# A change to a kernel

A Trainium2 kernel in raw Bass. Each change is traced through the code before it is run; then its result is given, and at the end why.

## The inputs

From the reference program:

~~~python
D_MODEL = 1024
BATCH = 1
SEQ = 512
DEPTH = 1
D_MIX = D_MODEL
D_A = D_MIX // 2
D_B = D_MIX - D_A
N_HEADS_A = 8
HEAD_DIM_A = D_A // N_HEADS_A
N_GROUPS_B = 8
GROUP_DIM_B = D_B // N_GROUPS_B
CHUNK = 128
CONV_WIDTH = 31
D_IN = 2 * D_A + 2 * D_B
D_FF = -(-8 * D_MODEL // (3 * 256)) * 256
N_MOD = 6
EPS = 1e-6
DEPTH_2 = 2
HEAD_DIM = 64
FOX_HEADS = 8
NSA_HEADS = 8
NSA_KV_GROUPS = 2
NSA_GROUP_SIZE = NSA_HEADS // NSA_KV_GROUPS
CMP_BLOCK = 32
CMP_STRIDE = 16
SLC_BLOCK = 64
N_SELECT = 16
WINDOW = 512
Q_BLOCK = 128
POOL_WINDOWS = (2, 4, 8, 16)
POOL_GROUP = D_MODEL // len(POOL_WINDOWS)
FFN_HIDDEN = -(-8 * D_MODEL // (3 * 256)) * 256
RMS_EPS = 1e-6
NEG_INF = -1e30
BIG = 1e30
N_EVEN = (DEPTH_2 + 1) // 2
N_ODD = DEPTH_2 // 2
MIX_WIDTH = (FOX_HEADS + NSA_HEADS) * HEAD_DIM
KV_DIM = NSA_KV_GROUPS * HEAD_DIM
IN_COLS = sum(IN_SIZES)
_drawn_inputs = setup_inputs
def setup_inputs(seed=0):
    out = dict(first_inputs(seed))
    for name, value in second_inputs(seed + 1).items():
        if name != "x":
            out[name + "_2"] = value
    return out
def setup_inputs(seed=0):
    import zlib
    import numpy as np
    out = dict(_drawn_inputs(seed))
    spreads = {}
    factors = {'b_in': 4.644, 'a_ln_g': 4.483, 'a_ln_b': 8.0, 'b_conv_b': 4.27, 'b_gn_b': 6.684}
    for name, (base, spread) in spreads.items():
        noise = np.random.default_rng([zlib.crc32(name.encode()), seed]).standard_normal(out[name].shape)
        drawn = base * np.exp(spread * noise) if base else spread * noise
        out[name] = __import__('jax').numpy.asarray(drawn.astype(out[name].dtype))
    for name, factor in factors.items():
        out[name] = (out[name] * factor).astype(out[name].dtype)
    return out
~~~

## The kernel

This version passes the check below. Parts that the changes do not touch are left out, as marked.

~~~python
from contextlib import ExitStack
import numpy as np
import concourse.bass as bass
from concourse import mybir
F32 = mybir.dt.float32
F32R = mybir.dt.float32r
ALU = mybir.AluOpType
ACT = mybir.ActivationFunctionType
P = 128
S = 512
D = 1024
C = D // P
TC = S // P
DA = D // 2
CA = DA // P
# ... lines 16 to 20 left out
KH = CF // 2
NH = 8
# ... lines 23 to 28 stand in the diff
          ("gn_b", 4), ("conv_b", 4), ("conv_w", 4 * TAPS), ("on_a", 4), ("on_b", 4), ("norm_g2", 64),
          ("pool_s", 8)]
COL = {}
_at = 0
for _n, _w in _SIZES:
# ... lines 34 to 44 stand in the diff
    _b += 0 if _n == "pool" else 4 * G[_n]
    _o += 8 if _n == "pool" else (2 if _n.startswith("ffo") else 4) * G[_n]
def build_program(nc, xT, vec, ada_w, w_in, w_out, ffi, ffo, ln_rows, ws, bs, att_w, att_out, bf, pe, w1, w2,
                  pool_w, f2i, f2o, outT):
    ctx = ExitStack()
    with ctx:
        def sb(name, shape, dt=F32):
            return ctx.enter_context(nc.sbuf_tensor(name, shape, dt))
        def sem(name):
            return ctx.enter_context(nc.semaphore(name))
        RAW = [sb(f"raw{i}", [P, KH * P]) for i in range(4)]
        WH = [sb(f"w_hi{i}", [P, KH * P], F32R) for i in range(2)]
        WL = [sb(f"w_lo{i}", [P, KH * P], F32R) for i in range(2)]
        X = sb("x_res", [P, C, S])
# ... lines 59 to 61 left out
        TMP2 = sb("tmp2", [P, 2, S])
        VEC = sb("vec_sb", [P, NVEC])
        MOD = sb("mod", [P, 64])
        GS = sb("gs", [P, 3, C])
        PG = sb("pool_gs", [P, C])
        CACT = sb("c_act", [P, C])
        IDN = sb("ident", [P, P])
        ONE = sb("ones", [P, P])
        STAT = sb("stat", [P, 16])
        NHALF = sb("nhalf", [P, 4])
        ACC = TMP2[:, 0, :]
# ... lines 73 to 79 stand in the diff
            U = lb("u_act", [P, CA, S])
            V = lb("v_act", [P, CA, S])
            Y = lb("y_pad", [P, CA, S + TAPS - 1])
            SIG = lb("sig", [P, S])
            CV = lb("conv", [P, CA, S])
# ... lines 85 to 88 left out
            YA = lb("ya", [P, CA, S])
            GD = lb("gd", [P, P])
            GSEL = lb("gsel", [P, 2])
            SELG = lb("selg", [GB, CA, P])
            BN = lb("bn", [P, TC, 6])
# ... lines 94 to 99 stand in the diff
            with ExitStack() as sub:
# ... lines 101 to 111 left out
            FB = lb2("fox_bias", [P, 2, 10 * P])
# ... lines 113 to 117 left out
            VF = lb2("vf", [P, S])
            VST = lb2("v_slc_tok", [P, TC, P])
            VWT = lb2("v_win_tok", [P, TC, P])
            FQ = lb2("fq", [P, S])
            FK = lb2("fk", [P, S])
            NQ = lb2("nq", [P, S])
# ... lines 124 to 136 left out
        with ExitStack() as life:
# ... lines 138 to 141 left out
            M = lb3("m_out", [P, C, S])
# ... lines 143 to 148 left out
        ld = [sem(f"raw_loaded{i}") for i in range(4)]
# ... lines 150 to 155 stand in the diff
            "const_ready", "pool_chain", "c_ready", "mod_ready"))
        store_done = sem("store_done")
        wait_held = sem("wait_held")
        x_ready = sem("x_final")
        n_ms = sem("norm_mean_square")
        n_rs = sem("norm_power")
        n_dg = sem("norm_diagonal")
        n_rb = sem("norm_broadcast")
        n_sq = sem("norm_squares")
        n_used = sem("norm_squares_summed")
        n_acc = sem("norm_running_sum")
        n_t = sem("normed_chunk")
# ... lines 168 to 187 stand in the diff
        def split_lo(n, par, s, kc):
            nc.vector.wait_ge(whi, n + 1)
            nc.vector.tensor_tensor(WL[par][:, 0:kc * P], RAW[s][:, 0:kc * P],
                                    WH[par][:, 0:kc * P].bitcast(F32), ALU.subtract).then_inc(wlo, 1)
# ... lines 192 to 204 left out
        def phase_splits(name, eng, step, evac):
            kc, nxt = kc_of(name), follow(name)
# ... lines 207 to 222 left out
        def block(n, par, kc, hi, lo, k0, bank, start, stop, ready=None):
# ... lines 224 to 239 left out
        def pe_down(name, hid_ready):
            with nc.tensor.Fori(0, G[name]) as g:
                for t in range(4):
                    if t % 2 == 0:
                        nc.tensor.wait_ge(ev[t // 2], O0[name] // 2 + g)
# ... lines 245 to 267 stand in the diff
                                    IDN[:, :].rearrange("p (i t) -> p i t", i=1).to_broadcast([P, TC, P]),
                                    STAT[:, 4:8].rearrange("p (i t) -> p i t", t=1).to_broadcast([P, TC, P]),
                                    ALU.mult).then_inc(n_dg, 1)
# ... lines 271 to 282 stand in the diff
                if shift is None:
                    nc.scalar.activation(HH[:, k0 + k, :], TMP[:, k % 2, :], ACT.Copy).then_inc(n_hi, 1)
# ... lines 285 to 287 left out
        def dve_parts(nj_, K, src, gain, k0=0, shift=None):
# ... lines 289 to 321 left out
        def act_m(nj_, name, m, b, done, gain, sqscale=None):
            nc.scalar.wait_ge(mm, done)
            nc.scalar.activation(M[:, bass.ds(m, 1), :], PS[b][:, :].rearrange("p (a s) -> p a s", a=1), ACT.Copy,
                                 scale=gain)
# ... lines 326 to 347 left out
        xs = [sem(f"x_renewed{j}") for j in range(5)]
# ... lines 349 to 368 left out
        j1 = {k: sem("p1_" + k) for k in (
            "vt", "vtc", "bn", "bna", "msv", "rsv", "ln1", "ln", "conv", "gm", "xc", "sq", "var", "v32", "sd", "rc",
            "r8t", "r8", "gb", "gx", "yb", "sp", "ya1", "ya")}
# ... lines 372 to 387 left out
        def _(sp):
# ... lines 389 to 417 stand in the diff
                        sp.wait_ge(wlo, N0[name] + 4 * g + s - 3)
                        load(s, src[bass.ds(base + 4 * g + s, 1), :, :].rearrange("a p n -> (a p) n"), width)
            sp.wait_ge(wlo, 16)
            load(0, w_out[0], C * P)
            for s in range(1, 4):
                sp.wait_ge(raw_used, 61 + s)
                load(s, w_out[s], C * P)
            stream("w_out", w_out, C * P, first=1)
            stream("ffi0", ffi, C * P)
            stream("ffo0", ffo, KH * P)
            stream("att5", att_w, C * P)
# ... lines 429 to 432 left out
            for s in range(4):
# ... lines 434 to 440 stand in the diff
            for k in range(C):
                sp.wait_ge(xs[4], k + 1)
                sp.dma_start(outT[:, k, :], X[:, k, :]).then_inc(store_done, 16)
            sp.wait_ge(store_done, 16 * C)
        @blk.gpsimd
        def _(pool):
            cnt = [0]
            def chain(ins):
                cnt[0] += 1
                ins.then_inc(pool_chain, 1)
                pool.wait_ge(pool_chain, cnt[0])
# ... lines 452 to 461 left out
            chain(pool.memset(SELG[:, :, :], 0.0))
            sg = SELG[:, :, :].rearrange("g c (h d) -> g c h d", h=2)
# ... lines 464 to 480 stand in the diff
            chain(pool.memset(W2B[:, :, :], 0.0))
# ... lines 482 to 498 left out
            chain(pool.memset(GTS[:, :, :, :], 1.0))
# ... lines 500 to 505 stand in the diff
                    for i in range(TC):
                        pool.wait_ge(a6["fb"], 8 * it + 4 * half + i + 1)
                        pool.sem_inc(wait_held, 1)
                        dst = FB[:, half, foff(i) + i * P:foff(i) + (i + 1) * P]
                        pool.affine_select(out=dst, in_=dst, compare_op=ALU.is_ge, fill=NEG, base=0,
                                           pattern=[[-1, P]], channel_multiplier=1).then_inc(a6["fbm"], 1)
            for r, q in (("r1", "q1"), ("r2", "q2")):
                pool_rsqrt(nj[r])
                if q == "q2":
                    for w in range(4):
                        chain(pool.iota(PINV[:, w, :], pattern=[[1, S]], base=1, channel_multiplier=0,
                                        allow_small_or_imprecise_dtypes=True))
# ... lines 518 to 548 stand in the diff
                if i >= 2:
                    pe_.wait_ge(j1["vtc"], i - 1)
# ... lines 551 to 560 stand in the diff
            for c in range(CA):
                pe_.wait_ge(j1["sq"], c + 1)
                for i in range(TC):
# ... lines 564 to 569 stand in the diff
                if c >= 2:
# ... lines 571 to 582 left out
            for c in range(CA):
# ... lines 584 to 593 stand in the diff
                    if t == 0:
# ... lines 595 to 607 stand in the diff
                block(N0[name] + 4 * g + t, t % 2, C, HH, HL, 0, PS[t % 2], True, True, ready)
            lin("att5", 0, 0, nj["q0"].lo)
# ... lines 610 to 645 left out
            with pe_.Fori(0, 4) as it:
# ... lines 647 to 680 left out
                def pv(x):
# ... lines 682 to 684 left out
                    bank = PS[6] if kind == "fox" else PS[7]
                    dst = bank[q, i * P:(i + 1) * P]
                    if kind == "cmp":
                        m = pe_.matmul(dst, VCT[:, q], PT[0:NCMP, x % 3, 0:P], start=True, stop=False,
                                       skip_group_check=True)
# ... lines 690 to 716 left out
            with pe_.Fori(0, G["att_out"]) as g:
                for t in range(4):
                    if t == 0:
# ... lines 720 to 737 stand in the diff
                    pe_.wait_ge(ev[mo], O0["pool"] // 2 + gr)
                    for k in range(2):
                        m = pe_.matmul(PS[mo][:, :], RAW[gr][:, (2 * mo + k) * P:(2 * mo + k + 1) * P],
                                       PIN[:, 2 * gr + k, :], start=(k == 0), stop=(k == 1))
# ... lines 742 to 767 stand in the diff
                b, c = n % 2, n // 2
# ... lines 769 to 773 left out
                elif n < 12:
# ... lines 775 to 780 stand in the diff
            for c in range(CA):
# ... lines 782 to 784 left out
                act.activation(TMP[:, c % 2, :], CV[:, c, :], ACT.Square).then_inc(j1["sq"], 1)
            act.wait_ge(j1["v32"], 1)
# ... lines 787 to 799 stand in the diff
            act_parts(nj["n2"], C, shift=lambda k: MOD[:, 24 + k:25 + k])
# ... lines 801 to 807 stand in the diff
                bank, b = PS[t % 2], t % 2
                if (g, t) == (0, 0):
                    act.wait_ge(ld_att, 16 * 7)
                    act.activation(LX, bank[0:NH, :], ACT.Identity, bias=BF[:, 0:1]).then_inc(ev[b], 1)
                    act.wait_ge(a5["abs"], 1)
                    act.activation(LE, LA, ACT.Exp, scale=-1.0).then_inc(a5["ex"], 1)
# ... lines 814 to 878 left out
            def evac6(g, t):
                act.wait_ge(mm, N0["att6"] + 4 * g + t + 1)
                bank, b = PS[t % 2], t % 2
                dst = (FQ, FK, VF, NQ)[t]
# ... lines 883 to 886 left out
            def m_phase(name, r, norm_col):
# ... lines 888 to 891 left out
                else:
                    phase_splits(name, act, act_step, lambda g, t: act_m(
# ... lines 894 to 935 stand in the diff
                c, k = taps[done[0]]
# ... lines 937 to 939 left out
                else:
                    dve.wait_ge(j1["conv"], done[0])
                    ins = dve.scalar_tensor_tensor(CV[:, c, :], Y[:, c, k:k + S], w, CV[:, c, :], ALU.mult, ALU.add)
                ins.then_inc(j1["conv"], 1)
# ... lines 944 to 950 stand in the diff
                    c = n // 2
                    dve.wait_ge(ev[1], c + 2)
                    dve.wait_ge(mm, n)
                    dve.scalar_tensor_tensor(Y[:, c, TAPS - 1:], PS[0][:, :], vcol("b_in", n - 1), SIG[:, :],
# ... lines 955 to 972 stand in the diff
            for i in range(TC):
# ... lines 974 to 976 left out
            dve.tensor_scalar(STAT[:, 8:12], MV[:, :, 1], EPS, None, ALU.add).then_inc(j1["msv"], 1)
# ... lines 978 to 982 left out
            for i in range(TC):
                dve.scalar_tensor_tensor(VT[:, i, :], VT[:, i, :], MV[:, i, 0:1], LNR[:, 0, :], ALU.subtract,
                                         ALU.mult).then_inc(j1["ln1"], 1)
            for i in range(TC):
                dve.wait_ge(j1["ln1"], i + 1)
                dve.scalar_tensor_tensor(VT[:, i, :], VT[:, i, :], STAT[:, 12 + i:13 + i], LNR[:, 1, :], ALU.mult,
                                         ALU.add).then_inc(j1["ln"], 1)
            dve.wait_ge(j1["var"], CA)
# ... lines 991 to 996 stand in the diff
            for c in range(CA):
                dve.wait_ge(j1["sp"], c + 1)
                dve.tensor_tensor(YA[:, c, :].rearrange("p (i t) -> p i t", i=TC),
                                  PS[2 + c % 2][:, :].rearrange("p (i t) -> p i t", i=TC),
                                  BS[:, c:c + 1, :].to_broadcast([P, TC, P]), ALU.add).then_inc(j1["ya1"], 1)
                dve.wait_ge(j1["ya1"], c + 1)
                dve.tensor_tensor(YA[:, c, :], YA[:, c, :], U[:, c, :], ALU.mult).then_inc(j1["ya"], 1)
# ... lines 1004 to 1018 stand in the diff
            dve.wait_ge(ff[0]["hid_lo"], CF)
# ... lines 1020 to 1026 stand in the diff
                    dve.wait_ge(xs[0], k - 1)
                dve.scalar_tensor_tensor(TMP[:, k % 2, :], X[:, k, :], GS[:, 2, k:k + 1], RB[:, :], ALU.mult,
# ... lines 1029 to 1035 stand in the diff
                done_n = N0["att5"] + 4 * g + t + 1
                if (g, t) == (0, 0):
                    dve.wait_ge(ev[0], O0["att5"] // 2 + 1)
                    dve.scalar_tensor_tensor(LA, LX, -1.0, LX, ALU.mult, ALU.max).then_inc(a5["abs"], 1)
# ... lines 1040 to 1044 left out
                elif t in (2, 3) and g == 0:
# ... lines 1046 to 1048 left out
                    src = PS[t % 2][:, :].rearrange("p (n j) -> p n j", j=16)
# ... lines 1050 to 1125 left out
            def m_phase(name, r):
                dve_clear_acc(nj[r])
                if name.startswith("ffo"):
                    phase_splits(name, dve, dve_step, lambda g, t: dve_m(nj[r], name, 2 * g + t // 2, t // 2, g) if t % 2 else None)
# ... lines 1130 to 1146 stand in the diff
            dve.reciprocal(PINV[:, :, 0:16], PINV[:, :, 0:16]).then_inc(p10["inv"], 1)
            for w in range(4):
                dve.memset(PINV[:, w, 16:S], 0.5 ** (w + 1)).then_inc(p10["inv"], 1)
            for k in range(C):
                dve.scalar_tensor_tensor(PUT[:, k, :], X[:, k, :], vcol("norm_g2", 32 + k), RB[:, :], ALU.mult,
                                         ALU.mult).then_inc(p10["u"], 1)
            for k in range(C):
# ... lines 1154 to 1164 left out
                dve.tensor_tensor(PTM[:, k % 2, :], PTM[:, k % 2, :], PINV[:, k // 2, :], ALU.mult).then_inc(p10["e"], 1)
# ... lines 1166 to 1168 left out
            for o in range(C):
# ... lines 1170 to 1184 stand in the diff
    return w.reshape(k // P, P, m // P, P).transpose(2, 1, 0, 3).reshape(m // P, P, k)
# ... lines 1186 to 1189 left out
def _layout(a):
# ... lines 1191 to 1213 left out
    ow = np.concatenate([ow[:512], ow[512:].reshape(2, 4, DH, D).transpose(1, 0, 2, 3).reshape(512, D)])
# ... lines 1215 to 1221 stand in the diff
        "att_out": _blocks(ow), "bf": a["fox_b_f_2"][0].reshape(NH, 1), "pe": a["nsa_cmp_pe_2"][0].transpose(2, 0, 1),
# ... lines 1223 to 1240 left out
~~~

## The check

Each version is built for the chip and then run in the instruction-level simulator with its race detector on. The run must end, and the outputs must be finite and agree with the reference within bounds. A version can fail by a data race, a semaphore race, a deadlock, NaN or inf, wrong values, a read of memory that it has not written, or a refusal by the build. The simulator fills memory that was never written with NaN and refuses most reads of bytes that still belong to an earlier tile. The race detector takes semaphore waits and drains, with what follows from them, as order. Queue order serves between TensorE's matmuls and transposes, except in the row-tile case below; on another engine it does not order a compute instruction's write after an earlier compute instruction's read, whatever the distance. It also counts as data races, when nothing orders them, two engines on one PSUM bank and 32-partition quadrant, reads included; two matmuls from different row tiles of one tiling mode into one bank and quadrant; and two Pool instructions in which different Q7 cores both read or both write the same 16 partitions, the cores being counted from each operand's start partition. A wait on an engine's compute instruction covers its earlier compute instructions. Most reads of SBUF or PSUM bytes last written under another tensor's name are refused, padding included.

## Change 1, to the kernel above

~~~diff
--- before.py
+++ after.py
@@ -23,6 +23,7 @@
 DH = 64
 NCMP = (S // 16) - 1
 CMPB = 32
+DVE_TAPS = 8
 EPS = 1e-6
 NEG = -1e30
 _SIZES = [("c", 8), ("ada_b", 64), ("norm1", 8), ("norm2", 8), ("normf", 8), ("b_in", 16), ("gn_g", 4),
@@ -34,11 +35,15 @@
     COL[_n] = _at
     _at += _w
 NVEC = _at
-R_ADA, R_P1 = 0, 4
+ADA_N = 8
+ADA_A = 2 * C
+ADA_B = (ADA_N - 2) * C
+R_P1 = ADA_A // 4
+EXTRA = [0, 0, ADA_B // 2 - 8, ADA_B // 2 - 8]
 G = {"w_out": 2, "ffi0": 11, "ffo0": 4, "att5": 2, "att6": 4, "att_out": 2, "ffi1": 11, "ffo1": 4,
      "pool": 1, "ffi2": 11, "ffo2": 4}
 ROUND, N0, O0 = {}, {}, {}
-_r, _b, _o = R_P1 + 16, 16, 2 + 16
+_r, _b, _o = R_P1 + 8, 16, 2 + 16
 for _n in ("w_out", "ffi0", "ffo0", "att5", "att6", "att_out", "ffi1", "ffo1", "pool", "ffi2", "ffo2"):
     ROUND[_n], N0[_n], O0[_n] = _r, _b, _o
     _r += G[_n]
@@ -73,7 +78,7 @@
         DG = TMP2[:, 1, :]
         LX, LA, LE, NG = TMP[0:NH, 0, :], TMP[0:NH, 1, :], TMP2[0:NH, 0, :], TMP2[0:3 * NH, 1, :]
         PS = [ctx.enter_context(nc.psum_tensor(f"bank{i}", [P, S], F32)) for i in range(8)]
-        NS, RB, ADA = PS[6], PS[7], PS[5]
+        NS, RB = PS[6], PS[7]
         with ExitStack() as life:
             def lb(name, shape, dt=F32):
                 return life.enter_context(nc.sbuf_tensor(name, shape, dt))
@@ -94,6 +99,7 @@
             MV = lb("mv", [P, TC, 2])
             R32 = lb("r32", [P, 3, 32])
             R8 = lb("r8", [GB, S])
+            AAC = lb("ada_acc", [P, ADA_N, D])
         with ExitStack() as life:
             def lb2(name, shape, dt=F32):
                 return life.enter_context(nc.sbuf_tensor(name, shape, dt))
@@ -150,6 +156,9 @@
         whi, wlo, mm = sem("w_hi_ready"), sem("w_lo_ready"), sem("block_multiplied")
         ev = [sem(f"bank{i}_evacuated") for i in range(2)]
         raw_used = sem("raw_block_used")
+        ada_used = sem("ada_block_added")
+        ada_mul = sem("ada_block_multiplied")
+        ada_sum = sem("ada_vector_summed")
         ld_x, ld_vec, ld_ln, ld_ws, ld_bs, ld_att = (sem(n) for n in (
             "x_loaded", "vec_loaded", "ln_loaded", "ws_loaded", "bs_loaded", "att_const_loaded"))
         const_ready, pool_chain, c_ready, mod_ready = (sem(n) for n in (
@@ -168,20 +177,21 @@
         n_hi = sem("normed_chunk_hi")
         n_lo = sem("normed_chunk_lo")
         class Norm:
-            def __init__(self, count, at):
+            def __init__(self, count, at, n_acc_):
                 self.count = count
                 self.sq, self.used, self.acc, self.t, self.hi, self.lo = at
-        kinds = (("n1", C, C, 0, C, C, C), ("na", CA, CA, 0, CA, CA, CA), ("nb", CA, CA, 0, CA, CA, CA),
-                 ("n2", C, 1, C + 1, C, C, C), ("nf", C, 1, C + 1, C, 0, 0), ("q0", C, C, 0, C, C, C),
-                 ("r1", 0, 1, C + 1, C, 0, 0), ("q1", C, C, 0, C, C, C), ("r2", 0, 1, C + 1, C, 0, 0),
-                 ("q2", C, C, 0, 0, 0, 0), ("r3", 0, 1, C + 1, C, 0, 0), ("q3", C, C, 0, C, C, C),
+                self.acc_end = at[2] + n_acc_
+        kinds = (("n1", C, 1, C - 1, C, C, C), ("na", CA, 1, CA - 1, CA, CA, CA), ("nb", CA, 1, CA - 1, CA, CA, CA),
+                 ("n2", C, 1, C + 1, C, C, C), ("nf", C, 1, C + 1, C, 0, 0), ("q0", C, 1, C - 1, C, C, C),
+                 ("r1", 0, 1, C + 1, C, 0, 0), ("q1", C, 1, C - 1, C, C, C), ("r2", 0, 1, C + 1, C, 0, 0),
+                 ("q2", C, 1, C - 1, 0, 0, 0), ("r3", 0, 1, C + 1, C, 0, 0), ("q3", C, 1, C - 1, C, C, C),
                  ("r4", 0, 1, C + 1, C, 0, 0))
         nj, at = {}, [0] * 6
         for q, (k, *counts) in enumerate(kinds):
-            nj[k] = Norm(q + 1, at)
+            nj[k] = Norm(q + 1, at, counts[2])
             at = [a + b for a, b in zip(at, counts)]
-        def split_hi(n, par, s, kc, rnd, first=False):
-            nc.scalar.wait_ge(ld[s], 16 * (rnd + 1))
+        def split_hi(n, par, s, kc, rnd, first=False, p1=False):
+            nc.scalar.wait_ge(ld[s], 16 * (rnd + 1 + (0 if p1 else EXTRA[s])))
             if not first:
                 nc.scalar.wait_ge(mm, n - 1)
             nc.scalar.activation(WH[par][:, 0:kc * P], RAW[s][:, 0:kc * P], ACT.Copy).then_inc(whi, 1)
@@ -245,23 +255,16 @@
                     nc.tensor.wait_ge(hid_ready, KH * (t % 2 + 1))
                     block(N0[name] + 4 * g + t, t % 2, KH, FH, FL, KH * (t % 2), PS[t // 2],
                           t % 2 == 0, t % 2 == 1)
-        def pe_sum_direct(nj_, K, ring):
-            for k in range(K):
-                nc.tensor.wait_ge(n_sq, nj_.sq + k + 1)
-                for i in range(TC):
-                    m = nc.tensor.matmul(NS[:, i:i + 1], ring[:, k % 2, i * P:(i + 1) * P], ONE[:, 0:1],
-                                         start=(k == 0 and i == 0), stop=(k == K - 1), skip_group_check=True)
-                m.then_inc(n_used, 1)
-        def pe_sum_acc(nj_, K):
-            nc.tensor.wait_ge(n_acc, nj_.acc + K + 1)
+        def pe_sum(nj_):
+            nc.tensor.wait_ge(n_acc, nj_.acc_end)
             for i in range(TC):
                 m = nc.tensor.matmul(NS[:, i:i + 1], ACC[:, i * P:(i + 1) * P], ONE[:, 0:1], start=True, stop=True)
             m.then_inc(n_used, 1)
         def pe_bcast(nj_):
             nc.tensor.wait_ge(n_dg, nj_.count)
             nc.tensor.matmul(RB[:, :], ONE[:, :], DG, start=True, stop=True).then_inc(n_rb, 1)
-        def dve_diag(nj_, used, width):
-            nc.vector.wait_ge(n_used, nj_.used + used)
+        def dve_diag(nj_, width):
+            nc.vector.wait_ge(n_used, nj_.used + 1)
             nc.vector.tensor_scalar(STAT[:, 0:4], NS[:, 0:4], 1.0 / width, EPS, ALU.mult, ALU.add).then_inc(n_ms, 1)
             nc.vector.wait_ge(n_rs, nj_.count)
             nc.vector.tensor_tensor(DG.rearrange("p (i t) -> p i t", i=TC),
@@ -271,12 +274,21 @@
         def pool_rsqrt(nj_):
             nc.gpsimd.wait_ge(n_ms, nj_.count)
             nc.gpsimd.tensor_tensor(STAT[:, 4:8], STAT[:, 0:4], NHALF[:, 0:4], ALU.pow).then_inc(n_rs, 1)
-        def act_squares(nj_, K, src, ready, ring):
+        def sq_p1(k):
+            return (U if k < CA else V)[:, k % CA, :]
+        def sq_m(k):
+            return M[:, k, :]
+        def act_squares(nj_, K, src, ready, dst):
             for k in range(K):
                 ready(k)
-                if k >= 2:
-                    nc.scalar.wait_ge(n_used, nj_.used + k - 1)
-                nc.scalar.activation(ring[:, k % 2, :], src(k), ACT.Square).then_inc(n_sq, 1)
+                nc.scalar.activation(dst(k), src(k), ACT.Square).then_inc(n_sq, 1)
+        def pool_sum(nj_, K, sq):
+            nc.gpsimd.wait_ge(n_sq, nj_.sq + 1)
+            for k in range(1, K):
+                nc.gpsimd.wait_ge(n_sq, nj_.sq + k + 1)
+                if k > 1:
+                    nc.gpsimd.wait_ge(n_acc, nj_.acc + k - 1)
+                nc.gpsimd.tensor_tensor(ACC, sq(k), sq(0) if k == 1 else ACC, ALU.add).then_inc(n_acc, 1)
         def act_parts(nj_, K, k0=0, shift=None):
             for k in range(K):
                 nc.scalar.wait_ge(n_t, nj_.t + k + 1)
@@ -389,29 +401,39 @@
             sp.dma_start(VEC[:, :], vec).then_inc(ld_vec, 16)
             def load(s, src, width):
                 sp.dma_start(RAW[s][:, 0:width], src).then_inc(ld[s], 16)
+            def ada_block(i):
+                return ada_w[bass.ds(i, 1), :, :].rearrange("a p n -> (a p) n")
             for s in range(4):
-                load(s, ada_w[s], C * P)
+                load(s, ada_w[s], D)
             sp.dma_start(X[:, :, :], xT).then_inc(ld_x, 16)
             with sp.Fori(1, 4) as r:
                 for s in range(4):
                     sp.wait_ge(raw_used, 4 * (r - 1) + s + 1)
-                    load(s, ada_w[bass.ds(4 * r + s, 1), :, :].rearrange("a p n -> (a p) n"), C * P)
-            sp.wait_ge(raw_used, 13)
-            load(0, w_in[0], C * P)
-            for s in range(1, 4):
-                sp.wait_ge(raw_used, 13 + s)
-                load(s, ada_w[15 + s], C * P)
+                    load(s, ada_block(4 * r + s), D)
+            for s in range(4):
+                sp.wait_ge(raw_used, ADA_A - 3 + s)
+                load(s, w_in[s] if s < 2 else ada_w[ADA_A + s - 2], D)
+            with sp.Fori(0, 7) as q:
+                for t in range(2):
+                    sp.wait_ge(wlo, 2 * q + t + 1)
+                    load(t, w_in[bass.ds(2 * q + t + 2, 1), :, :].rearrange("a p n -> (a p) n"), D)
+                    for i in range(3 * t, 3 * t + 3):
+                        sp.wait_ge(ada_used, 6 * q + i + 1)
+                        load(2 + i % 2, ada_block(6 * q + i + ADA_A + 2), D)
             sp.dma_start(LNR[:, :, :], ln_rows.rearrange("(o a) n -> o a n", o=1).to_broadcast([P, 2, DA])).then_inc(ld_ln, 16)
             sp.dma_start(WS[:, :, :], ws).then_inc(ld_ws, 16)
             for h in range(HA):
                 half = h % 2
                 sp.dma_start(BS[64 * half:64 * half + 64, h // 2, :], bs[h:h + 1, :].to_broadcast([64, P])).then_inc(ld_bs, 16)
-            with sp.Fori(1, 16) as st:
-                sp.wait_ge(wlo, st)
-                load(0, w_in[bass.ds(st, 1), :, :].rearrange("a p n -> (a p) n"), C * P)
-                for s in range(1, 4):
-                    sp.wait_ge(raw_used, 3 * st + 13 + s)
-                    load(s, ada_w[bass.ds(3 * st + 15 + s, 1), :, :].rearrange("a p n -> (a p) n"), C * P)
+            for i in range(ADA_B - 4, ADA_B):
+                sp.wait_ge(ada_used, i - 1)
+                load(2 + i % 2, ada_w[ADA_A + i], D)
+            for s in range(4):
+                if s < 2:
+                    sp.wait_ge(wlo, 15 + s)
+                else:
+                    sp.wait_ge(ada_used, ADA_B - 3 + s)
+                load(s, w_out[s], C * P)
             def stream(name, src, width, base=0, first=0):
                 with sp.Fori(first, G[name]) as g:
                     for s in range(4):
@@ -434,7 +456,7 @@
                 sp.wait_ge(wlo, N0["ffi2"] - 3 + s)
                 load(s, pool_w[s], 4 * P)
             for s in range(4):
-                sp.wait_ge(raw_used, 64 + s + 1)
+                sp.wait_ge(raw_used, ADA_A + s + 1)
                 load(s, f2i[44 + s], C * P)
             stream("ffi2", f2i, C * P, base=44, first=1)
             stream("ffo2", f2o, KH * P, base=16)
@@ -464,17 +486,25 @@
             chain(pool.affine_select(out=sg, in_=sg, compare_op=ALU.not_equal, fill=1.0, base=0,
                                      pattern=[[-2, CA], [-1, 2], [0, 64]], channel_multiplier=1))
             chain(pool.memset(Y[:, :, 0:TAPS - 1], 0.0))
+            chain(pool.memset(AAC[:, 2:, :], 0.0))
             pool.memset(ONE[:, :], 1.0).then_inc(const_ready, 1)
             for b in range(2):
                 pool.sem_inc(ev[b], 1)
+            pool_sum(nj["n1"], C, sq_p1)
+            pool_rsqrt(nj["n1"])
+            with pool.Fori(0, ADA_N - 2) as j:
+                acc = AAC[:, bass.ds(2 + j, 1), :].rearrange("p a n -> p (a n)")
+                for k in range(C):
+                    pool.wait_ge(ada_mul, 8 * j + k + 1)
+                    pool.tensor_tensor(acc, RAW[2 + k % 2][:, 0:D], acc, ALU.add).then_inc(ada_used, 1)
             pool.wait_ge(ld_ws, 16)
             pool.affine_select(out=WS[:, :, :], in_=WS[:, :, :], compare_op=ALU.is_ge, fill=0.0, base=0,
                                pattern=[[0, HA], [1, P]], channel_multiplier=-1).then_inc(const_ready, 1)
-            pool_rsqrt(nj["n1"])
             pool.wait_ge(j1["msv"], 1)
             pool.tensor_tensor(STAT[:, 12:16], STAT[:, 8:12], NHALF[:, :], ALU.pow).then_inc(j1["rsv"], 1)
-            pool_rsqrt(nj["na"])
-            pool_rsqrt(nj["nb"])
+            for q, sq in (("na", sq_p1), ("nb", lambda k: sq_p1(CA + k))):
+                pool_sum(nj[q], CA, sq)
+                pool_rsqrt(nj[q])
             pool_rsqrt(nj["n2"])
             pool_rsqrt(nj["nf"])
             chain(pool.memset(W1B[:, :, :, :], 0.0))
@@ -500,6 +530,7 @@
             for h in range(NH):
                 chain(pool.memset(SL[:, h:h + 1], 2.0 ** -(h + 1)))
             pool.nop().then_inc(const_ready, 1) if False else pool.memset(STAT[:, 15:16], 0.0).then_inc(const_ready, 1)
+            pool_sum(nj["q0"], C, sq_m)
             pool_rsqrt(nj["q0"])
             with pool.Fori(0, 4) as it:
                 for half in range(2):
@@ -518,31 +549,29 @@
                     for w in range(4):
                         chain(pool.tensor_scalar(PINV[:, w, :], PINV[:, w, :], float(2 ** (w + 1)), None, ALU.min))
                     pool.memset(PCS[:, :, 0:16], 0.0).then_inc(p10["z"], 1)
+                pool_sum(nj[q], C, sq_m)
                 pool_rsqrt(nj[q])
             pool_rsqrt(nj["r3"])
+            pool_sum(nj["q3"], C, sq_m)
             pool_rsqrt(nj["q3"])
             pool_rsqrt(nj["r4"])
         @blk.tensor
         def _(pe_):
-            def ada(s, col, rnd):
-                pe_.wait_ge(ld[s], 16 * (rnd + 1))
+            def ada_sums(j, bank, sem_, count):
+                pe_.wait_ge(sem_, count)
                 for k in range(C):
-                    m = pe_.matmul(ADA[:, bass.ds(col, 1)], RAW[s][:, k * P:(k + 1) * P], CACT[:, k:k + 1],
-                                   start=(k == 0), stop=(k == C - 1))
-                m.then_inc(raw_used, 1)
+                    m = pe_.matmul(bank[:, C * j + k:C * j + k + 1], AAC[:, j, k * P:(k + 1) * P], ONE[:, 0:1],
+                                   start=True, stop=True)
+                m.then_inc(ada_sum, 1)
             pe_.wait_ge(const_ready, 1)
-            pe_sum_direct(nj["n1"], C, TMP2)
-            pe_.wait_ge(c_ready, 1)
-            with pe_.Fori(0, 4) as r:
-                for s in range(4):
-                    ada(s, 4 * r + s, r)
+            pe_sum(nj["n1"])
+            for j in range(2):
+                ada_sums(j, PS[5], raw_used, C * (j + 1))
             pe_bcast(nj["n1"])
             with pe_.Fori(0, 4) as g:
                 for t in range(4):
                     pe_.wait_ge(ev[t % 2], 2 * g + t // 2 + 1)
                     block(4 * g + t, t % 2, C, HH, HL, 0, PS[t % 2], True, True, nj["n1"].lo if t == 0 else None)
-                    for s in range(1, 4):
-                        ada(s, 12 * g + 3 * t + 15 + s, 4 * g + t + 4)
             pe_.wait_ge(ev[0], 7)
             pe_.wait_ge(ev[1], 7)
             for i in range(TC):
@@ -551,10 +580,11 @@
                 for c in range(CA):
                     m = pe_.transpose(PS[2 + i % 2][:, c * P:(c + 1) * P], V[:, c, i * P:(i + 1) * P], IDN[:, :])
                 m.then_inc(j1["vt"], 1)
+            pe_.wait_ge(ev[0], 9)
+            for j in range(2, 6):
+                ada_sums(j, PS[0], ada_used, C * (j - 1))
             for c in range(CA):
                 pe_.wait_ge(j1["conv"], TAPS * (c + 1))
-                if c == 0:
-                    pe_.wait_ge(mod_ready, 4)
                 if c >= 2:
                     pe_.wait_ge(j1["xc"], c - 1)
                 pe_.matmul(PS[4 + c % 2][:, :], GD[:, :], CV[:, c, :], start=True, stop=True).then_inc(j1["gm"], 1)
@@ -564,6 +594,8 @@
                     m = pe_.matmul(NS[:, 8 * i + 2 * c:8 * i + 2 * c + 2], TMP[:, c % 2, i * P:(i + 1) * P],
                                    GSEL[:, :], start=True, stop=True)
                 m.then_inc(j1["var"], 1)
+            for j in range(6, ADA_N):
+                ada_sums(j, PS[0], ada_used, C * (j - 1))
             pe_.wait_ge(const_ready, 2)
             pe_.wait_ge(j1["ln"], TC)
             for c in range(CA):
@@ -584,10 +616,11 @@
                 if c >= 2:
                     pe_.wait_ge(j1["gx"], c - 1)
                 pe_.matmul(PS[4 + c % 2][:, :], SELG[:, c, :], R8[:, :], start=True, stop=True).then_inc(j1["gb"], 1)
-            pe_sum_direct(nj["na"], CA, TMP2)
+            pe_sum(nj["na"])
             pe_bcast(nj["na"])
-            pe_sum_direct(nj["nb"], CA, TMP2)
+            pe_sum(nj["nb"])
             pe_bcast(nj["nb"])
+            pe_.wait_ge(mod_ready, 4)
             with pe_.Fori(0, G["w_out"]) as g:
                 for t in range(4):
                     pe_.wait_ge(ev[t % 2], O0["w_out"] // 2 + 2 * g + t // 2)
@@ -595,13 +628,13 @@
                         pe_.wait_ge(n_lo, nj["na"].lo + CA)
                         pe_.wait_ge(n_lo, nj["nb"].lo + CA)
                     block(N0["w_out"] + 4 * g + t, t % 2, C, HH, HL, 0, PS[t % 2], True, True)
-            pe_sum_acc(nj["n2"], C)
+            pe_sum(nj["n2"])
             pe_bcast(nj["n2"])
             pe_phase("ffi0", HH, HL, nj["n2"].lo)
             pe_down("ffo0", ff[0]["hid_lo"])
-            pe_sum_acc(nj["nf"], C)
+            pe_sum(nj["nf"])
             pe_bcast(nj["nf"])
-            pe_sum_direct(nj["q0"], C, TMP2)
+            pe_sum(nj["q0"])
             pe_bcast(nj["q0"])
             def lin(name, g, t, ready=None):
                 pe_.wait_ge(ev[t % 2], O0[name] // 2 + 2 * g + t // 2)
@@ -720,18 +753,18 @@
                         pe_.wait_ge(a6["ol"], 8)
                     pe_.wait_ge(ev[t % 2], O0["att_out"] // 2 + 2 * g + t // 2)
                     block(N0["att_out"] + 4 * g + t, t % 2, C, AH, AL, 0, PS[t % 2], True, True)
-            pe_sum_acc(nj["r1"], C)
+            pe_sum(nj["r1"])
             pe_bcast(nj["r1"])
-            pe_sum_direct(nj["q1"], C, TMP2)
+            pe_sum(nj["q1"])
             pe_bcast(nj["q1"])
             pe_phase("ffi1", HH, HL, nj["q1"].lo)
             pe_down("ffo1", ff[1]["hid_lo"])
-            pe_sum_acc(nj["r2"], C)
+            pe_sum(nj["r2"])
             pe_bcast(nj["r2"])
-            pe_sum_direct(nj["q2"], C, TMP2)
+            pe_sum(nj["q2"])
             pe_bcast(nj["q2"])
             for gr in range(4):
-                pe_.wait_ge(ld[gr], 16 * (ROUND["pool"] + 1))
+                pe_.wait_ge(ld[gr], 16 * (ROUND["pool"] + 1 + EXTRA[gr]))
                 pe_.wait_ge(p10["in"], 2 * gr + 2)
                 for mo in range(2):
                     o = 2 * gr + mo
@@ -742,26 +775,26 @@
                     if mo == 0:
                         m.then_inc(p10["d"], 1)
                 m.then_inc(raw_used, 1)
-            pe_sum_acc(nj["r3"], C)
+            pe_sum(nj["r3"])
             pe_bcast(nj["r3"])
-            pe_sum_direct(nj["q3"], C, TMP2)
+            pe_sum(nj["q3"])
             pe_bcast(nj["q3"])
             pe_phase("ffi2", HH, HL, nj["q3"].lo)
             pe_down("ffo2", ff[2]["hid_lo"])
-            pe_sum_acc(nj["r4"], C)
+            pe_sum(nj["r4"])
             pe_bcast(nj["r4"])
         @blk.scalar
         def _(act):
             act.wait_ge(ld_vec, 16)
             act.activation(CACT[:, :], VEC[:, COL["c"]:COL["c"] + C], ACT.Silu).then_inc(c_ready, 1)
             act.wait_ge(ld_x, 16)
-            act_squares(nj["n1"], C, lambda k: X[:, k, :], lambda k: None, TMP2)
-            split_hi(0, 0, 0, C, R_P1, first=True)
+            act_squares(nj["n1"], C, lambda k: X[:, k, :], lambda k: None, sq_p1)
+            split_hi(0, 0, 0, C, R_P1, first=True, p1=True)
+            split_hi(1, 1, 1, C, R_P1, first=True, p1=True)
             act_parts(nj["n1"], C, shift=lambda k: MOD[:, k:k + 1])
-            split_hi(1, 1, 0, C, R_P1 + 1, first=True)
             for n in range(16):
                 if n < 14:
-                    split_hi(n + 2, n % 2, 0, C, R_P1 + n + 2)
+                    split_hi(n + 2, n % 2, n % 2, C, R_P1 + (n + 2) // 2, p1=True)
                 else:
                     split_hi(n + 2, n % 2, n - 14, C, ROUND["w_out"])
                 act.wait_ge(mm, n + 1)
@@ -775,6 +808,10 @@
                     act.activation(V[:, n - 8, :], PS[b][:, :], ACT.Gelu, bias=vcol("b_in", n)).then_inc(ev[b], 1)
                 else:
                     act.activation(U[:, n - 12, :], PS[b][:, :], ACT.Gelu, bias=vcol("b_in", n)).then_inc(ev[b], 1)
+                for i in range(3 * n, 3 * n + 3):
+                    act.wait_ge(ld[2 + i % 2], 16 * (R_P1 + i // 2 + 1))
+                    act.activation(RAW[2 + i % 2][:, 0:D], RAW[2 + i % 2][:, 0:D], ACT.Copy,
+                                   scale=CACT[:, i % C:i % C + 1]).then_inc(ada_mul, 1)
             for i in range(TC):
                 act.wait_ge(j1["vt"], i + 1)
                 act.activation(VT[:, i, :], PS[2 + i % 2][:, :], ACT.Copy).then_inc(j1["vtc"], 1)
@@ -787,13 +824,13 @@
             act.activation(R32[:, 1, :], R32[:, 0, :], ACT.Sqrt).then_inc(j1["sd"], 1)
             act.wait_ge(j1["r8t"], 1)
             act.activation(R8[:, :], RB[0:GB, :], ACT.Copy).then_inc(j1["r8"], 1)
-            act_squares(nj["na"], CA, lambda k: YA[:, k, :], lambda k: act.wait_ge(j1["ya"], k + 1), TMP2)
+            act_squares(nj["na"], CA, lambda k: YA[:, k, :], lambda k: act.wait_ge(j1["ya"], k + 1), sq_p1)
             act_parts(nj["na"], CA)
             for c in range(CA):
                 act.wait_ge(j1["gx"], c + 1)
                 act.activation(CV[:, c, :], CV[:, c, :], ACT.Silu, bias=vcol("gn_b", c),
                                scale=vcol("gn_g", c)).then_inc(j1["yb"], 1)
-            act_squares(nj["nb"], CA, lambda k: CV[:, k, :], lambda k: act.wait_ge(j1["yb"], k + 1), TMP2)
+            act_squares(nj["nb"], CA, lambda k: CV[:, k, :], lambda k: act.wait_ge(j1["yb"], k + 1), lambda k: sq_p1(CA + k))
             act_parts(nj["nb"], CA, k0=CA)
             phase_splits("w_out", act, act_step,
                          lambda g, t: act_gated(nj["n2"], "w_out", 4 * g + t, t % 2, 2 * g + t // 2))
@@ -801,7 +838,7 @@
             phase_splits("ffi0", act, act_step, lambda g, t: act_ffi("ffi0", ff[0], g, t))
             phase_splits("ffo0", act, act_step,
                          lambda g, t: act_gated(nj["nf"], "ffo0", 2 * g + t // 2, t // 2, g) if t % 2 else None)
-            act_squares(nj["q0"], C, lambda k: X[:, k, :], lambda k: act.wait_ge(xs[0], k + 1), TMP2)
+            act_squares(nj["q0"], C, lambda k: X[:, k, :], lambda k: act.wait_ge(xs[0], k + 1), sq_m)
             act_parts(nj["q0"], C)
             def evac5(g, t):
                 act.wait_ge(mm, N0["att5"] + 4 * g + t + 1)
@@ -894,42 +931,52 @@
                         nj[r], name, 4 * g + t, t % 2, N0[name] + 4 * g + t + 1,
                         VEC[:, bass.ds(COL["norm_g2"] + norm_col + 4 * g + t, 1)]))
             m_phase("att_out", "r1", 8)
-            act_squares(nj["q1"], C, lambda k: X[:, k, :], lambda k: act.wait_ge(xs[1], k + 1), TMP2)
+            act_squares(nj["q1"], C, lambda k: X[:, k, :], lambda k: act.wait_ge(xs[1], k + 1), sq_m)
             act_parts(nj["q1"], C)
             phase_splits("ffi1", act, act_step, lambda g, t: act_ffi("ffi1", ff[1], g, t))
             m_phase("ffo1", "r2", 24)
-            act_squares(nj["q2"], C, lambda k: X[:, k, :], lambda k: act.wait_ge(xs[2], k + 1), TMP2)
+            act_squares(nj["q2"], C, lambda k: X[:, k, :], lambda k: act.wait_ge(xs[2], k + 1), sq_m)
             for o in range(C):
                 gr, mo = divmod(o, 2)
                 if mo == 0:
                     act.wait_ge(p10["d"], gr + 1)
                 else:
-                    act.wait_ge(raw_used, 64 + gr + 1)
+                    act.wait_ge(raw_used, ADA_A + gr + 1)
                 act.activation(M[:, o, :], PS[mo][:, :], ACT.Copy, scale=PG[:, o:o + 1])
                 act.wait_ge(n_acc, nj["r3"].acc + o)
                 act.activation(TMP[:, mo, :], PS[mo][:, :], ACT.Square, scale=vcol("pool_s", o)).then_inc(ev[mo], 1)
             split_hi(N0["ffi2"], 0, 0, C, ROUND["ffi2"])
             split_hi(N0["ffi2"] + 1, 1, 1, C, ROUND["ffi2"])
-            act_squares(nj["q3"], C, lambda k: X[:, k, :], lambda k: act.wait_ge(xs[3], k + 1), TMP2)
+            act_squares(nj["q3"], C, lambda k: X[:, k, :], lambda k: act.wait_ge(xs[3], k + 1), sq_m)
             act_parts(nj["q3"], C)
             phase_splits("ffi2", act, act_step, lambda g, t: act_ffi("ffi2", ff[2], g, t))
             m_phase("ffo2", "r4", 56)
         @blk.vector
         def _(dve):
-            dve.wait_ge(const_ready, 1)
-            dve_diag(nj["n1"], C, D)
-            dve.wait_ge(ld_vec, 16)
-            dve.wait_ge(raw_used, 16)
-            dve.tensor_tensor(MOD[:, 0:16], ADA[:, 0:16], VEC[:, COL["ada_b"]:COL["ada_b"] + 16], ALU.add).then_inc(mod_ready, 1)
+            dve.memset(AAC[:, 0:2, :], 0.0).then_inc(mod_ready, 1)
             dve.wait_ge(mod_ready, 1)
+            dve.wait_ge(c_ready, 1)
+            for i in range(ADA_A):
+                dve.wait_ge(ld[i % 4], 16 * (i // 4 + 1))
+                if i:
+                    dve.wait_ge(raw_used, i)
+                j, k = divmod(i, C)
+                dve.scalar_tensor_tensor(AAC[:, j, :], RAW[i % 4][:, 0:D], CACT[:, k:k + 1], AAC[:, j, :], ALU.mult,
+                                         ALU.add).then_inc(raw_used, 1)
+                if i == ADA_A - 4:
+                    dve.wait_ge(const_ready, 1)
+                    dve_diag(nj["n1"], D)
+            split_lo(0, 0, 0, C)
+            split_lo(1, 1, 1, C)
+            dve.wait_ge(ada_sum, 2)
+            dve.tensor_tensor(MOD[:, 0:16], PS[5][:, 0:16], VEC[:, COL["ada_b"]:COL["ada_b"] + 16], ALU.add).then_inc(mod_ready, 1)
+            dve.wait_ge(mod_ready, 2)
             def gain(slot, scale0, norm):
                 return dve.scalar_tensor_tensor(GS[:, slot, :], MOD[:, scale0:scale0 + C], 1.0,
                                                 VEC[:, COL[norm]:COL[norm] + C], ALU.add, ALU.mult)
             gain(0, 8, "norm1").then_inc(mod_ready, 1)
-            dve.wait_ge(mod_ready, 2)
+            dve.wait_ge(mod_ready, 3)
             dve_parts(nj["n1"], C, lambda k: X[:, k, :], lambda k: GS[:, 0, k:k + 1], shift=lambda k: MOD[:, k:k + 1])
-            split_lo(0, 0, 0, C)
-            split_lo(1, 1, 0, C)
             taps = [(c, k) for c in range(CA) for k in range(TAPS)]
             done = [0]
             def tap():
@@ -944,7 +991,7 @@
                 done[0] += 1
             for n in range(16):
                 if n < 14:
-                    split_lo(n + 2, n % 2, 0, C)
+                    split_lo(n + 2, n % 2, n % 2, C)
                 else:
                     split_lo(n + 2, n % 2, n - 14, C)
                 if n < 8 and n % 2:
@@ -955,18 +1002,11 @@
                                              ALU.add, ALU.mult).then_inc(ev[0], 1)
                     dve.wait_ge(ev[0], c + 2)
                 if n >= 1:
-                    for _ in range(9 if n > 1 else 6):
+                    for _ in range(DVE_TAPS):
                         if done[0] < len(taps) and (n >= 7 or taps[done[0]][0] <= (n - 1) // 2):
                             tap()
             while done[0] < len(taps):
                 tap()
-            dve.wait_ge(raw_used, 64)
-            dve.tensor_tensor(MOD[:, 16:64], ADA[:, 16:64], VEC[:, COL["ada_b"] + 16:COL["ada_b"] + 64], ALU.add).then_inc(mod_ready, 1)
-            dve.tensor_tensor(PG[:, :], VEC[:, COL["pool_s"]:COL["pool_s"] + C],
-                              VEC[:, COL["norm_g2"] + 40:COL["norm_g2"] + 48], ALU.mult).then_inc(mod_ready, 1)
-            dve.wait_ge(mod_ready, 3)
-            gain(1, 32, "norm2").then_inc(mod_ready, 1)
-            gain(2, 56, "normf").then_inc(mod_ready, 1)
             for i in range(TC):
                 dve.wait_ge(j1["vtc"], i + 1)
                 dve.bn_stats(BN[:, i, :], VT[:, i, :]).then_inc(j1["bn"], 1)
@@ -991,6 +1031,13 @@
             dve.tensor_scalar(R32[:, 0, :], NS[:, 0:32], EPS, None, ALU.add).then_inc(j1["v32"], 1)
             dve.wait_ge(j1["sd"], 1)
             dve.reciprocal(R32[:, 2, :], R32[:, 1, :]).then_inc(j1["rc"], 1)
+            dve.wait_ge(ada_sum, ADA_N)
+            dve.tensor_tensor(MOD[:, 16:64], PS[0][:, 16:64], VEC[:, COL["ada_b"] + 16:COL["ada_b"] + 64], ALU.add).then_inc(mod_ready, 1)
+            dve.tensor_tensor(PG[:, :], VEC[:, COL["pool_s"]:COL["pool_s"] + C],
+                              VEC[:, COL["norm_g2"] + 40:COL["norm_g2"] + 48], ALU.mult).then_inc(mod_ready, 1)
+            dve.wait_ge(mod_ready, 5)
+            gain(1, 32, "norm2").then_inc(mod_ready, 1)
+            gain(2, 56, "normf").then_inc(mod_ready, 1)
             dve.wait_ge(ld_bs, 16 * HA)
             dve.wait_ge(ev[0], 9)
             dve.wait_ge(ev[1], 9)
@@ -1004,15 +1051,15 @@
             for c in range(CA):
                 dve.wait_ge(j1["gb"], c + 1)
                 dve.tensor_tensor(CV[:, c, :], CV[:, c, :], PS[4 + c % 2][:, :], ALU.mult).then_inc(j1["gx"], 1)
-            dve_diag(nj["na"], CA, DA)
+            dve_diag(nj["na"], DA)
             dve_parts(nj["na"], CA, lambda k: YA[:, k, :], lambda k: vcol("on_a", k))
-            dve_diag(nj["nb"], CA, DA)
+            dve_diag(nj["nb"], DA)
             dve_parts(nj["nb"], CA, lambda k: CV[:, k, :], lambda k: vcol("on_b", k), k0=CA)
             dve_clear_acc(nj["n2"])
-            dve.wait_ge(mod_ready, 6)
+            dve.wait_ge(mod_ready, 7)
             phase_splits("w_out", dve, dve_step, lambda g, t: dve_gated(
                 nj["n2"], "w_out", (4 * g + t, N0["w_out"] + 4 * g + t + 1), t % 2, 16))
-            dve_diag(nj["n2"], 1, D)
+            dve_diag(nj["n2"], D)
             dve_parts(nj["n2"], C, lambda k: X[:, k, :], lambda k: GS[:, 1, k:k + 1],
                       shift=lambda k: MOD[:, 24 + k:25 + k])
             phase_splits("ffi0", dve, dve_step, lambda g, t: dve_ffi("ffi0", ff[0], g, t))
@@ -1020,7 +1067,7 @@
             dve_clear_acc(nj["nf"])
             phase_splits("ffo0", dve, dve_step, lambda g, t: dve_gated(
                 nj["nf"], "ffo0", (2 * g + t // 2, N0["ffo0"] + 4 * g + t + 1), t // 2, 40) if t % 2 else None)
-            dve_diag(nj["nf"], 1, D)
+            dve_diag(nj["nf"], D)
             dve.wait_ge(n_rb, nj["nf"].count)
             for k in range(C):
                 if k >= 2:
@@ -1029,7 +1076,7 @@
                                          ALU.mult).then_inc(n_t, 1)
                 dve.wait_ge(n_t, nj["nf"].t + k + 1)
                 dve.tensor_scalar(X[:, k, :], TMP[:, k % 2, :], MOD[:, 48 + k:49 + k], None, ALU.add).then_inc(xs[0], 1)
-            dve_diag(nj["q0"], C, D)
+            dve_diag(nj["q0"], D)
             dve.wait_ge(xs[0], C)
             dve_parts(nj["q0"], C, lambda k: X[:, k, :], lambda k: vcol("norm_g2", k))
             def evac5(g, t):
@@ -1130,17 +1177,17 @@
                 else:
                     phase_splits(name, dve, dve_step, lambda g, t: dve_m(nj[r], name, 4 * g + t, t % 2, 2 * g + t // 2))
             m_phase("att_out", "r1")
-            dve_diag(nj["r1"], 1, D)
+            dve_diag(nj["r1"], D)
             dve_add_normed(nj["r1"], xs[1])
-            dve_diag(nj["q1"], C, D)
+            dve_diag(nj["q1"], D)
             dve.wait_ge(xs[1], C)
             dve_parts(nj["q1"], C, lambda k: X[:, k, :], lambda k: vcol("norm_g2", 16 + k))
             phase_splits("ffi1", dve, dve_step, lambda g, t: dve_ffi("ffi1", ff[1], g, t))
             dve.wait_ge(ff[1]["hid_lo"], CF)
             m_phase("ffo1", "r2")
-            dve_diag(nj["r2"], 1, D)
+            dve_diag(nj["r2"], D)
             dve_add_normed(nj["r2"], xs[2])
-            dve_diag(nj["q2"], C, D)
+            dve_diag(nj["q2"], D)
             dve.wait_ge(xs[2], C)
             dve.wait_ge(n_rb, nj["q2"].count)
             dve.wait_ge(p10["z"], 1)
@@ -1170,15 +1217,15 @@
                 dve_m(nj["r3"], "pool", o, o % 2, o // 2)
             split_lo(N0["ffi2"], 0, 0, C)
             split_lo(N0["ffi2"] + 1, 1, 1, C)
-            dve_diag(nj["r3"], 1, D)
+            dve_diag(nj["r3"], D)
             dve_add_normed(nj["r3"], xs[3])
-            dve_diag(nj["q3"], C, D)
+            dve_diag(nj["q3"], D)
             dve.wait_ge(xs[3], C)
             dve_parts(nj["q3"], C, lambda k: X[:, k, :], lambda k: vcol("norm_g2", 48 + k))
             phase_splits("ffi2", dve, dve_step, lambda g, t: dve_ffi("ffi2", ff[2], g, t))
             dve.wait_ge(ff[2]["hid_lo"], CF)
             m_phase("ffo2", "r4")
-            dve_diag(nj["r4"], 1, D)
+            dve_diag(nj["r4"], D)
             dve_add_normed(nj["r4"], xs[4])
 def _blocks(w):
     k, m = w.shape
@@ -1215,7 +1262,8 @@
     pw = a["pool_w_2"][0].reshape(4, 2, P, 2, P).transpose(0, 2, 3, 1, 4).reshape(4, P, 4 * P)
     out = {
         "xT": a["x"][0].T.reshape(C, P, S).transpose(1, 0, 2), "vec": vec,
-        "ada_w": np.concatenate([_blocks(a["ada_w"][0]), _blocks(a["ada_f_w"])]),
+        "ada_w": np.concatenate([a["ada_w"][0], a["ada_f_w"]], axis=1).reshape(C, P, ADA_N, D).transpose(
+            2, 0, 1, 3).reshape(ADA_N * C, P, D),
         "w_in": np.concatenate(order), "w_out": _blocks(a["w_out"][0]), "ffi": gu(f[:CF], f[CF:]),
         "ffo": _down(a["w_ffn_out"][0]), "ln_rows": np.stack([a["a_ln_g"][0], a["a_ln_b"][0]]),
         "ws": a["a_spatial_w"][0].transpose(2, 0, 1), "bs": a["a_spatial_b"][0], "att_w": att,
~~~

### Trace

1. The diff in order.
 - Constants: `DVE_TAPS = 8`, `ADA_N = 8`, `ADA_A = 16`, `ADA_B = 48`, `R_P1 = 4`, `EXTRA = [0, 0, 16, 16]`; `_r` starts at 12.
 - Bank 5 loses the alias `ADA`; the new buffer `AAC` is [P, 8, 1024] F32 in the first life scope; new semaphores are `ada_used`, `ada_mul`, `ada_sum`.
 - Norm counts: `acc_end` is added, and direct sums become Pool sums into `ACC` counted by `n_acc`.
 - Helpers: `split_hi` gets `p1`, `pe_sum` replaces two functions, and squares go to `U`/`V` or `M`.
 - SP: new load order for `ada_w`, `w_in` and the first four `w_out` blocks.
 - Pool: `AAC[:, 2:, :]` is cleared, then a 6 by 8 loop adds blocks into it.
 - TensorE: `ada_sums` into PS[5] and PS[0]. ScalarE: scaling of RAW[2] and RAW[3] in place. VectorE: 16 fused blocks, then the MOD updates. Host: `ada_w` layout.

2. Layout and slot counts. `ada_w` becomes [64, P, 1024], and block 8j+k holds input rows of chunk k for output vector j. Slots 0 and 1 take 4 ada loads, 1 w_in load and 7 more, so 12. The next load is number 13, and `ROUND["w_out"]` is 12, so the wait is 16*13. Slots 2 and 3 take 4 loads plus 24 of the 48 late blocks, so 28. Then w_out is number 29 = 12 + 1 + 16. The `EXTRA` arithmetic agrees.

3. VectorE part of ada. `dve.memset(AAC[:, 0:2, :], 0.0)` increments `mod_ready`, followed by a wait for 1. Trip i = 0 reads slot 0 after `ld[0]` is 16. Trip 1 waits `raw_used` 1, trip 15 waits 15. Each trip reads and writes `AAC[:, j, :]`, and each waits for the completion of the preceding one. The accumulation chain here is ordered. TensorE reads vector 0 after `raw_used` 8 and vector 1 after 16. `dve_diag` at i = 12 needs `n_used`, from `pe_sum`, from Pool's seven adds, from ScalarE's squares; none of these needs `raw_used` 13 or later, so no cycle appears.

4. Pool sum of n1. For k = 1 `ACC` is written from sq(1) and sq(0). For k = 2 there is a wait `n_acc` >= acc + 1, and for k = 7 a wait for acc + 6. Thus every read of `ACC` follows a completion wait. TensorE waits for `acc_end`, 7 for n1, which matches seven adds.

5. Pool accumulation of the late blocks. The lines are `acc = AAC[:, bass.ds(2 + j, 1), :]`, `pool.wait_ge(ada_mul, 8 * j + k + 1)` and `pool.tensor_tensor(acc, RAW[2 + k % 2][:, 0:D], acc, ALU.add).then_inc(ada_used, 1)`. At j = 0, k = 0 the wait is `ada_mul` 1, and the add reads acc (cleared through `chain`) and writes it. At k = 1 the wait is `ada_mul` 2, and the add reads what k = 0 wrote. Question: does anything make k = 1 follow the completion of k = 0? No wait on `ada_used` stands on Pool.

6. The indirect route is tested. `ada_mul` i + 1 comes from ScalarE's scaling of block i, which waits for that block's load. Blocks 0 and 1 are loaded by the `for s in range(4)` lines after `raw_used` 15 and 16, without any `ada_used` wait. So trip 1 has no path from trip 0. In the loop, SP waits `ada_used` 6q+i+1 and then loads block 6q+i+2. For block 20 this is `ada_used` 19, which covers blocks 0 to 18 and leaves 19 out. Blocks 19 and 20 share j = 2, so again the adjacent pair is unordered. For block 47 the wait is `ada_used` 46, covering up to block 45, not 46. ScalarE's wait on `mm` leads to TensorE and VectorE splits, not to the previous Pool add.

7. Whether Pool's queue closes it. The stated detector accepts waits and drains, with queue order serving between TensorE's matmuls and transposes, except in the row-tile case. In the Trainium skill's GPSIMD Engine Reference, completion gates those waiting on an instruction's semaphore and does not hold back the next Pool instruction. Its stale-byte warning concerns a different core's partitions. Here both adds start at partition 0, so each core meets its own partitions and the different-core rule is not the issue. The read of just-written bytes still has no wait, and write after write on `acc` has none either. This is an unordered pair of accesses to SBUF.

8. SP after the new hunk. The old lines after `stream` remain: `sp.wait_ge(wlo, 16)`, `load(0, w_out[0], C * P)`, then `sp.wait_ge(raw_used, 61 + s)` for s = 1 to 3. The new hunk has already loaded all four w_out blocks. Printed increments of `raw_used` are now 16 from VectorE and 4 from the pool phase, in all 20, which agrees with `ADA_A + gr + 1`. The wait for 62 cannot be met, and the four pool increments themselves come after w_out. SP stops there, and later w_out blocks 4 to 7 never arrive. This is a certain deadlock.

9. The second `load(0, w_out[0])` is another access to test. It follows `wlo` 16 and, by the earlier load for s = 3, `ada_used` 47. The latter covers ScalarE's `split_hi(16)`, since `ada_mul` 47 is raised at n = 15. It does not cover VectorE's `split_lo(16)`, which reads RAW[0] and raises `wlo` to 17. That read and the second DMA write are unordered too.

10. Remaining places. `ada_sums` for vectors 2 to 7 writes columns 16 to 63 of bank 0 after `ev[0]` 9; counts 8*(j-1) run 8 to 48, matching `ada_used`. VectorE waits `ada_sum` 8 before reading columns 16:64. `mod_ready` is 1 after the memset, 2 and 3 for the first part, 5 after MOD and PG, and 7 after the gains, matching the waits. The overlay of `AAC` with other life scopes and its full space sum rest on lines left out.

11. Weighing. Two faults hold on every schedule. The unordered Pool accumulation appears at blocks 0 and 1, early in phase 1. The SP stall on `raw_used` 62 comes only after all 48 late blocks and the w_in stream. The detector should therefore meet the race on `AAC` first, and if that pair were tolerated, the RAW[0] race would still precede the stall. The forecast is a data race, with deadlock as the alternative.

Verdict before the run: it fails with a data race (chance of passing: 2 in 100).

### Result

The version failed with a data race.

~~~text
RaceCondition: Single-core race (core 0)
READ(ada_acc) without proper synchronization with prior op WRITE(ada_acc) which is Pool instruction #28, but this READ is only synchronized with Pool instructions through #27.
Prior Instruction I-785 :  PL TensorTensor out=[dt.float32@ada_acc_set:R[Pool_tmp_792][[8192, 128], [1, 1024]]] in=[dt.float32@raw2_set:[[1408, 128], [1, 1024]], dt.float32@ada_acc_set:R[Pool_tmp_792][[8192, 128], [1, 1024]]] op=AluOpType.add  update:S[ada_block_added]++1
Current Instruction I-797 :  PL TensorTensor wait:S[ada_block_multiplied]>=R[Pool_tmp_794] out=[dt.float32@ada_acc_set:R[Pool_tmp_792][[8192, 128], [1, 1024]]] in=[dt.float32@raw3_set:[[1408, 128], [1, 1024]], dt.float32@ada_acc_set:R[Pool_tmp_792][[8192, 128], [1, 1024]]] op=AluOpType.add  update:S[ada_block_added]++1
~~~

## Trying a fix

Steps 5 and 6 found this: I-785 and I-797 are the adds at k = 0 and k = 1 on `ada_acc`, with only `ada_block_multiplied` awaited. Pool must await `ada_used`. Step 8's leftover SP lines go too, and `w_out[0]` must load before the wait for `ada_used` 43.

~~~diff
--- before.py
+++ after.py
@@ -426,12 +426,12 @@
                 half = h % 2
                 sp.dma_start(BS[64 * half:64 * half + 64, h // 2, :], bs[h:h + 1, :].to_broadcast([64, P])).then_inc(ld_bs, 16)
+            for s in range(2):
+                sp.wait_ge(wlo, 15 + s)
+                load(s, w_out[s], C * P)
             for i in range(ADA_B - 4, ADA_B):
                 sp.wait_ge(ada_used, i - 1)
                 load(2 + i % 2, ada_w[ADA_A + i], D)
-            for s in range(4):
-                if s < 2:
-                    sp.wait_ge(wlo, 15 + s)
-                else:
-                    sp.wait_ge(ada_used, ADA_B - 3 + s)
+            for s in range(2, 4):
+                sp.wait_ge(ada_used, ADA_B - 3 + s)
                 load(s, w_out[s], C * P)
             def stream(name, src, width, base=0, first=0):
@@ -440,9 +440,4 @@
                         sp.wait_ge(wlo, N0[name] + 4 * g + s - 3)
                         load(s, src[bass.ds(base + 4 * g + s, 1), :, :].rearrange("a p n -> (a p) n"), width)
-            sp.wait_ge(wlo, 16)
-            load(0, w_out[0], C * P)
-            for s in range(1, 4):
-                sp.wait_ge(raw_used, 61 + s)
-                load(s, w_out[s], C * P)
             stream("w_out", w_out, C * P, first=1)
             stream("ffi0", ffi, C * P)
@@ -497,4 +492,5 @@
                 for k in range(C):
                     pool.wait_ge(ada_mul, 8 * j + k + 1)
+                    pool.wait_ge(ada_used, 8 * j + k)
                     pool.tensor_tensor(acc, RAW[2 + k % 2][:, 0:D], acc, ALU.add).then_inc(ada_used, 1)
             pool.wait_ge(ld_ws, 16)
~~~

Each add now follows the previous add's completion. At n = 14 ScalarE awaits `w_out[0]` before scaling block 42, while SP awaited `ada_used` 43 before loading it; the new order breaks that cycle, since `wlo` 15 and 16 come earlier. Slots keep 13 and 29 loads through the first four `w_out` blocks. The main risk is hidden: `M` now holds squares for `q0`, and its overlay with attention buffers rests on left-out lines. Passing is somewhat more likely than not. Chance of passing: 60 in 100.

The patched version passed the check.

The run confirms the patch in the simulator; it was not run on a chip. It cures the race and gives up the overlap of adjacent adds into one slice; the wait at k = 0 is more order than `acc` needs. The try guessed at left-out lines for `M`. The SP hunks, not run alone, are not proven; no other printed place needs mending.

## Why change 1 failed

The deciding rule comes from the check: on Pool, queue order does not stand in for a completion wait. Before the change TensorE accumulated these products in bank 5, where queue order serves.

A stall stood behind the race. A queue must not wait for a count whose raiser first waits for that queue's later load: ScalarE's `split_hi(16)` needed `w_out[0]` before block 42 could be scaled, and SP wanted `ada_used` 43 before it loaded `w_out[0]`. The kept `raw_used` 62 wait was a second stall, since the printed increments total 20. Both follow from the code; no run showed them.

Chip harm from the add pair is unclear. Both adds start at partition 0, so each core meets its own partitions, while the Trainium skill's GPSIMD Engine Reference warns of stale reads across different cores.

The trace in hindsight. The forecast was right. Steps 5 to 7 decided it, and the message confirms such a pair.

Step 8, "SP stops there": false. SP stops earlier, at `ada_used` 43 before loading block 44. "The new hunk has already loaded all four w_out blocks" is false too: those loads lie behind the same stop.

Step 9, "for s = 3, `ada_used` 47": the value is 48.

Step 11, "comes only after all 48 late blocks": false; block 44 is never loaded. "the RAW[0] race would still precede the stall" is false too: that load lies behind the stop.

The patched version loads `w_out[0]` before block 44 and drops the `raw_used` 62 wait and the second load. The space doubt in step 10 rested on left-out lines; the pass settles it for the simulator.

To carry over. When an accumulation moves from TensorE to another engine, check that each add is ordered after the completion of the previous add into the same slice, by a wait or an explicit drain, or by what follows from one; a wait for its input alone need not be enough. When one queue interleaves two load streams, check the last trips for a consumer that needs the other stream's next load first.
